# A change to a kernel

A Trainium2 kernel in raw Bass. Each change is traced through the code before it is run; then its result is given, and at the end why.

## The inputs

From the reference program:

~~~python
D_MODEL = 1024
BATCH = 1
SEQ = 256
DEPTH = 2
HEAD_DIM = 64
ROT_DIM = HEAD_DIM // 4
ROPE_THETA = 500000.0
NORM_EPS = 1e-6
NEG_INF = -1e30
Q_BLOCK = 128
NSA_HEADS = 8
NSA_GROUPS = 2
NSA_HPG = NSA_HEADS // NSA_GROUPS
CMP_LEN = 32
CMP_STRIDE = 16
CMP_HIDDEN = 256
SLC_LEN = 64
SLC_TOPN = 8
WINDOW = 256
SB_HEADS = 8
GLA_HEADS = 4
GLA_DK = 64
GLA_DV = 128
GLA_RANK = 16
GLA_TAU = 16.0
GLA_CHUNK = 64
FOX_HEADS = 8
BRANCH_WIDTH = 512
N_BRANCH = 4
D_FF = 4 * D_MODEL
NSA_QW = NSA_HEADS * HEAD_DIM
NSA_KVW = NSA_GROUPS * HEAD_DIM
SB_W = SB_HEADS * HEAD_DIM
FOX_W = FOX_HEADS * HEAD_DIM
SPLITS = (NSA_QW, NSA_KVW, NSA_KVW, NSA_KVW, NSA_KVW, NSA_KVW, NSA_KVW, NSA_HEADS * 3,
          SB_W, SB_W, SB_W,
          GLA_HEADS * GLA_DK, GLA_HEADS * GLA_DK, GLA_HEADS * GLA_DV, GLA_RANK, GLA_HEADS * GLA_DV,
          FOX_W, FOX_W, FOX_W, FOX_HEADS,
          N_BRANCH * D_MODEL)
D_IN = sum(SPLITS)
GRID_W = 64
CTX_LEN = 256
N_MIXERS = 2
GQA_HEADS = 16
def setup_inputs(seed=0):
    out = dict(first_inputs(seed))
    for name, value in second_inputs(seed + 1).items():
        if name != "x":
            out[name + "_2"] = value
    return out
def setup_inputs(seed=0):
    import zlib
    import numpy as np
    out = dict(_drawn_inputs(seed))
    spreads = {}
    factors = {'b_gate': 8.0,
     'nsa_cmp_pos_k': 8.0,
     'nsa_cmp_pos_v': 2.741,
     'gla_b_alpha': 3.336,
     'gla_norm': 6.631,
     'fox_b_f': 2.712,
     'norm_final': 2.959,
     'ctx_2': 3.538,
     'gqa_q_norm_2': 8.0,
     'gqa_k_norm_2': 8.0,
     'mla_q_norm_2': 8.0,
     'mla_kv_norm_2': 8.0}
    for name, (base, spread) in spreads.items():
        noise = np.random.default_rng([zlib.crc32(name.encode()), seed]).standard_normal(out[name].shape)
        drawn = base * np.exp(spread * noise) if base else spread * noise
        out[name] = jnp.asarray(drawn.astype(out[name].dtype))
    for name, factor in factors.items():
        out[name] = (out[name] * factor).astype(out[name].dtype)
    return out
~~~

## The kernel

This version passes the check below. Parts that the changes do not touch are left out, as marked.

~~~python
from collections import namedtuple
from contextlib import ExitStack
import numpy as np
import concourse.bass as bass
from concourse import mybir
F32, BF16, I32, U16 = mybir.dt.float32, mybir.dt.bfloat16, mybir.dt.int32, mybir.dt.uint16
F32R = mybir.dt.float32r
ACT = mybir.ActivationFunctionType
ALU = mybir.AluOpType
AX = mybir.AxisListType
P = 128
D, S, DEPTH = 1024, 256, 2
KD = D // P
TT = S // P
HD = 64
HALF_HEADS = 4
N_CMP, CMP_LEN, CMP_STRIDE, CMP_HID = 15, 32, 16, 256
N_GATE = 24
GLA_H, GLA_DV, GLA_RANK, GLA_TAU = 4, 128, 16, 16.0
FFK = 4 * D // P
# ... lines 21 to 28 left out
MLA_QK = HD + PE_DIM
ALPHA = (2.0 * DEPTH) ** 0.25
MOD_PARTS = 6
MODC = MOD_PARTS * KD
# ... lines 33 to 37 left out
ROW_MIX, ROW_FF, ROW_GATE, ROW_GLB, ROW_GLN, ROW_PEK, ROW_PEV, N_ROWS = 0, 8, 16, 48, 50, 51, 67, 83
LEVELS = [128, 0, 64, 32, 16, 8, 4, 2, 1]
SLOT = 528 * KD
N_SLOTS = 4
# ... lines 42 to 47 left out
    row, col = i[:, None], i[None, :]
# ... lines 49 to 62 left out
    end = np.arange(N_CMP) * CMP_STRIDE + CMP_LEN - 1
# ... lines 64 to 87 left out
    swap, angle = np.zeros((P, P), np.float32), np.zeros((P, S), np.float32)
    inv = (GRID_THETA ** (-np.arange(0, axis, 2, dtype=np.float32) / np.float32(axis))).astype(np.float32)
    tok = np.arange(S)
    for base in range(start, P, period):
# ... lines 92 to 99 left out
    at, parts, n = {}, [], 0
    for name, a in tables.items():
        at[name] = (n, a.shape[1])
# ... lines 103 to 107 left out
        self.banks, self.n, self.filled, self.uses = banks, len(banks), 0, 0
        self.full = sem(label + "_full")
# ... lines 110 to 113 left out
        self.pair, self.banks, self.n, self.full, self.free_sems = pair, pair.banks, pair.n, pair.full, pair.free_sems
        self.order = {name: pair.uses + i for i, name in enumerate(uses)}
# ... lines 116 to 118 left out
    def claim(self, pe, name):
        i = self.order[name]
        assert i == self.pair.filled, (name, i, self.pair.filled)
        self.pair.filled += 1
        if i >= self.n:
            pe.wait_ge(self.free_sems[i % self.n], i // self.n)
        return self.bank(name)
    def arrived(self, eng, name):
        eng.wait_ge(self.full, self.order[name] + 1)
        return self.bank(name)
    def taken(self, eng, *names):
        for name in names:
            i = self.order[name]
            eng.wait_ge(self.free_sems[i % self.n], i // self.n + 1)
    def free(self, name):
        return self.free_sems[self.order[name] % self.n]
class Weights:
    def __init__(self, sem, label, ring, slots, tiles, held, before={}):
        self.tiles, self.ring, self.slots, self.before = tiles, ring, slots, before
        self.order = {tile[0]: i for i, tile in enumerate(tiles)}
        self.loaded = [sem(f"{label}_loaded{s}") for s in range(N_SLOTS)]
        count, self.ready, self.held, self.last = [0] * N_SLOTS, [], dict(held), []
# ... lines 141 to 148 left out
    def load(self, sp, first=0, stop=None):
# ... lines 150 to 156 left out
    def arrived(self, pe, name):
        i = self.order[name]
        pe.wait_ge(self.loaded[self.slots[i]], self.ready[i])
        return self.slot(i)
class Split:
    def __init__(self, sem, label, weights, ring_low, buffers, parts, freed):
        self.weights, self.ring_low, self.buffers, self.freed, self.parts = weights, ring_low, buffers, freed, parts
        self.order = {part[0:2]: i for i, part in enumerate(parts)}
# ... lines 165 to 167 left out
        at = self.weights.order[name]
# ... lines 169 to 173 left out
    def high(self, i):
# ... lines 175 to 181 left out
    def make_low(self, nc, dve, *which):
        for i in which:
            if i < len(self.parts):
                dve.wait_ge(self.high_made, i + 1)
                nc.vector.tensor_tensor(self.part(i, True), self.part(i, False), self.high(i).bitcast(F32), ALU.subtract)\
                    .then_inc(self.cut, 1)
    def arrived(self, pe, name, which):
        i = self.order[name, which]
        pe.wait_ge(self.cut, i + 1)
        return self.high(i), self.part(i, True)
def product(nc, out, a, b, start, stop):
# ... lines 193 to 199 stand in the diff
    def __call__(self, ins):
        self.n += 1
        ins.then_inc(self.sem, 1)
        self.eng.wait_ge(self.sem, self.n)
class Carver:
    def __init__(self, whole, at=0):
        self.whole, self.at = whole, at
    def take(self, *dims):
        n = int(np.prod(dims))
        part = self.whole[:, self.at:self.at + n]
# ... lines 210 to 216 left out
def first_layer(nc, l, T, dram, out, sem, chip, prev):
    x, consts, masks = chip["x"], chip["consts"], chip["masks"]
    cos, sin, silu_c = chip["cos"], chip["sin"], chip["silu_c"]
    work = Carver(chip["work"])
    cols = work.take(N_ROWS)
# ... lines 222 to 250 left out
    yT = work.take(4 * 4, S)
# ... lines 252 to 255 left out
    stat, rstd = work.take(TT), work.take(TT)
# ... lines 257 to 265 left out
    xn = flat_y[:, 0:TT * D].rearrange("p (t d) -> p t d", t=TT)
    wk1_sb = flat_y.rearrange("p (k n) -> p k n", k=CMP_LEN // 2)
    sq = flat_y[:, TT * D:TT * D + D]
    entry = Carver(chip["work"], after_hT - KD * S)
    entry_sq = entry.take(KD, S).rearrange("p k s -> p (k s)")[:, 0:D]
    entry_xn = entry.take(TT, D)
# ... lines 272 to 276 left out
    ada_gap = fxv
# ... lines 278 to 283 left out
    hidden_low, hidden_high = rounded("hidden_low", hidden_at, FFK, S), rounded("hidden_high", hidden_at + FFK * S, FFK, S)
    hT_low = rounded("hT_low", after_hT - KD * S, KD, S)
    hT_high = [chip["hT_high"], rounded("hT_high2", after_hT, KD, S)]
# ... lines 287 to 294 left out
    x_kept = (dram["x"] if l == 0 else out).rearrange("b (t p) d -> p (b t) d", p=P)
    K = lambda name: consts[:, T["f32"][name][0]:sum(T["f32"][name])]
    M = lambda name: masks[:, T["bf16"][name][0]:sum(T["bf16"][name])]
    ident, one, eps = K("ident"), K("one"), K("eps")
# ... lines 299 to 306 left out
    NJ = len(jobs)
    PAIRS = NJ // 2
    soft_jobs = [j for j in range(NJ) if jobs[j][0] != "sb"]
# ... lines 310 to 314 left out
    ada_late = list(range(len(ada_steps), MODC // 4))
    step_fills = []
    for i in range(4 * KD):
# ... lines 318 to 320 left out
        if i - 1 in ada_steps:
            step_fills.append(f"adT{ada_steps.index(i - 1)}")
        if i in ada_steps:
            step_fills.append(f"ada{ada_steps.index(i)}")
# ... lines 325 to 331 stand in the diff
                    "fva", "fvb0", "fvb1", "fc"]
# ... lines 333 to 348 stand in the diff
    whole = (slice(None), slice(None), slice(None))
    def in_tile(name, c0, n, last):
        return name, KD, n, [(whole, w_in[:, :, c0:c0 + n])], done(last)
    down_used = sem("down_used")
    branch = dram["w_branch"][l:l + 1].rearrange("l n c d -> (l n) c d")
    def branch_tile(f):
        cols, parts = slice(256 * f, 256 * f + 256), []
        for at, n in enumerate(BRANCHES):
            k = slice(4 * at, 4 * at + 4)
            if n == 0:
                src = branch[0].rearrange("(g c d) m -> g d c m", g=2, d=HD)
# ... lines 360 to 391 left out
    tiles += [(f"down{i}", 4, D, [(whole, w_ff2[:, 4 * i:4 * i + 4, :])], (down_used, 2 * i + 2) if i < 7 else (OT.full, OT.order["down3"] + 1)) for i in range(8)]
# ... lines 393 to 399 left out
    W = Weights(sem, "w", chip["ring"], slots, tiles, prev.held, {"up1": done("wo11")})
# ... lines 401 to 415 left out
    Y = Split(sem, "in", W, chip["ring_low"], chip["ring_high"], parts, freed)
# ... lines 417 to 422 left out
    rstd_ready = sem("rstd_ready")
    xn_ready = sem("xn_ready")
# ... lines 425 to 445 left out
    sb_later = sem("sb_later")
# ... lines 447 to 456 stand in the diff
        row_load(ROW_MIX, KD, layer_of("norm_mix").rearrange("l (r p) -> (l r) p", p=P))
        row_load(ROW_FF, KD, layer_of("norm_ff").rearrange("l (r p) -> (l r) p", p=P))
        row_load(ROW_GATE, 4 * KD, layer_of("b_gate").rearrange("l (r p) -> (l r) p", p=P))
# ... lines 460 to 463 left out
    def sync(sp):
        def row_load(at, n, src):
            sp.dma_start(rows[at:at + n, :], src).then_inc(rows_in, 16)
# ... lines 467 to 469 left out
        W.load(sp, 0, 2)
        yield
# ... lines 472 to 482 stand in the diff
        sp.dma_start(w_alpha[0:GLA_RANK, :], layer_of("gla_w_alpha").rearrange("l r n -> (l r) n")).then_inc(small_in, 16)
# ... lines 484 to 491 stand in the diff
    def tensor(pe):
        def mm(out, lhsT, rhs, start, stop):
            return nc.tensor.matmul(out, lhsT, rhs, start=start, stop=stop)
# ... lines 495 to 502 stand in the diff
        def gemm(out, w, cols, t):
            for k in range(KD):
                last = product(nc, out, [part[:, k, t * P:t * P + P] for part in mixer_x], [part[:, k, cols] for part in w],
                               k == 0, k == KD - 1)
            return last
        def token_major(name, tile, first=0):
            banks = [PROJ.claim(pe, f"{name}{t}") for t in range(TT)]
            for b in range(2):
                w = Y.arrived(pe, tile, first + 256 * b)
                for t in range(TT):
                    last = gemm(banks[t][:, 256 * b:256 * b + 256], w, slice(0, 256), t)
                    if b == 1:
                        last.then_inc(PROJ.full, 1)
# ... lines 516 to 536 stand in the diff
# ... lines 537 to 539 left out
        if l == 0:
# ... lines 541 to 551 stand in the diff
        gemm_T(ps[:, S:2 * S], Y.arrived(pe, "kwg", 0), slice(0, P))
        w = Y.arrived(pe, "kvs", 0)
        gemm_T(ps[:, 0:S], w, slice(0, P)).then_inc(PROJ.full, 1)
        ps = PROJ.claim(pe, "vs")
# ... lines 556 to 558 left out
        w = Y.arrived(pe, "kwg", P)
        ps = PROJ.claim(pe, "vwg")
# ... lines 561 to 566 stand in the diff
            mm(ps[:, :], K("rot"), nsaT[:, 2 * i:2 * i + 2, :], True, True).then_inc(PT.full, 1)
        rope(0)
# ... lines 569 to 589 left out
        ps = SC.claim(pe, "kc2")
# ... lines 591 to 597 left out
        ps = SC.claim(pe, "la")
# ... lines 599 to 602 left out
        ps = SC.claim(pe, "rope_kc")
# ... lines 604 to 607 left out
        ps = SC.claim(pe, "vc2")
# ... lines 609 to 655 left out
        ps = PROJ.claim(pe, "fva")
# ... lines 657 to 685 left out
        ps = PROJ.claim(pe, "fc")
# ... lines 687 to 723 left out
        def turned(m):
            for e in range(2):
                j = 2 * m + e
                if jobs[j][0] == "sb":
# ... lines 728 to 730 left out
                    add = lambda out, neg, rhs: nc.tensor.matmul(out, K(neg), rhs, start=False, stop=True, skip_group_check=True)
# ... lines 732 to 741 left out
        def output(m):
# ... lines 743 to 762 left out
            if last_of:
                last.then_inc(OT.full, 1)
# ... lines 765 to 776 stand in the diff
            gemm_T(ps[:, 0:S], w, slice(i % 2 * P, i % 2 * P + P)).then_inc(PROJ.full, 1)
# ... lines 778 to 821 left out
        for h in range(2):
            banks = [PROJ.claim(pe, f"wo{h}{t}") for t in range(TT)]
            for b in range(2):
                w = Y.arrived(pe, f"out{h}", 4 * b)
                for t in range(TT):
# ... lines 827 to 832 left out
                    if b == 1:
# ... lines 834 to 851 stand in the diff
        downs = [SC.claim(pe, "down0"), SC.claim(pe, "down1"), OT.claim(pe, "down2"), OT.claim(pe, "down3")]
        for i in range(8):
# ... lines 854 to 868 stand in the diff
        link = chip["act_link"]
        def f(out, in_, func, **kw):
            return nc.scalar.activation(out, in_, func, **kw)
        def copy(out, in_, **kw):
            return f(out, in_, ACT.Copy, **kw)
# ... lines 874 to 892 stand in the diff
            return f(out, out, ACT.Ln, bias=one)
        def level_exp(k):
            act.wait_ge(lv_diff, k + 1)
            link(f(lv_d[:, k % 2], lv_d[:, k % 2], ACT.Abs))
            f(lv_d[:, k % 2], lv_d[:, k % 2], ACT.Exp, scale=-1.0 / GLA_TAU).then_inc(lv_exp, 1)
        def row_load(at, n, src):
            act.dma_start(rows[at:at + n, :], src).then_inc(rows_in, 16)
        if l == 0:
            load_rows(row_load)
# ... lines 902 to 926 stand in the diff
            take(name, hid_p[:, i], slice(0, CMP_HID))
        for i, name in enumerate(("hkT", "hvT")):
# ... lines 929 to 931 left out
            f(gelu_e, gelu_t, ACT.Exp, scale=-2.0 * GELU_C).then_inc(gelu_exp, 1)
            if i == 0:
                SC.taken(act, name)
        ps = PROJ.arrived(act, "ga")
# ... lines 936 to 940 left out
        ps = SC.arrived(act, "kc2")
        copy(kcT, ps[:, 0:N_CMP]).then_inc(SC.free("kc2"), 1)
        ps = SC.arrived(act, "la")
        for c in range(2):
            link(f(gla_t[:, c, :], ps[:, c * S:(c + 1) * S], ACT.Abs, bias=cols[:, ROW_GLB + c:ROW_GLB + c + 1]))
        link(f(gla_t, gla_t, ACT.Exp, scale=-1.0))
        f(gla_t, gla_t, ACT.Ln, bias=one).then_inc(la_log, 1)
        for t in range(TT):
            take(f"gv{t}", glv[:, t, :])
        ps = SC.arrived(act, "vc2")
# ... lines 951 to 974 left out
        for g in range(2):
            for i in range(2):
                ps = PT.arrived(act, f"pc{g}{i}")
                copy(pcT[g][0:N_CMP, 2 * i:2 * i + 2, :], ps[0:N_CMP, :].rearrange("p (c s) -> p c s", c=2))\
                    .then_inc(PT.free(f"pc{g}{i}"), 1)
        act.wait_ge(fox_in, 1)
        log1p_exp_neg_abs(log_f, fox_t).then_inc(fox_log, 1)
        for t in range(TT):
# ... lines 983 to 985 left out
            link(f(gl_stat[:, t], gl_stat[:, t], ACT.Ln, scale=1.0 / GLA_DV, bias=eps))
# ... lines 987 to 995 stand in the diff
                .then_inc(PROJ.free(f"g{i}"), 1)
            if i in (2, 3):
                t = i - 2
                ps = PROJ.arrived(act, f"gyT{t}")
                src = ps[:, :].rearrange("p (h s) -> p h s", h=GLA_H)
                high = copy(gla_high[:, :, t * P:(t + 1) * P], src, scale=cols[:, ROW_GLN:ROW_GLN + 1])
                copy(yT[:, 8:12, t * P:(t + 1) * P], src, scale=cols[:, ROW_GLN:ROW_GLN + 1]).then_inc(PROJ.free(f"gyT{t}"), 1)
                if t == TT - 1:
                    high.then_inc(y_rounded, 1)
# ... lines 1005 to 1061 left out
        copy(sb_high[:, :, :], yT[:, 4:8, :]).then_inc(y_rounded, 1)
        for fc in range(KD // 2):
            part = slice(2 * fc, 2 * fc + 2)
            act.wait_ge(mixed_whole, fc + 1)
            copy(mixed_high[:, part, :], mixedT[:, part, :], scale=0.5).then_inc(mixed_rounded, 1)
# ... lines 1067 to 1075 stand in the diff
            f(part, ps[:, :], ACT.Relu).then_inc(PROJ.free(f"up{i}"), 1)
# ... lines 1077 to 1080 left out
    def gpsimd(pool):
        if l > 0:
# ... lines 1083 to 1088 stand in the diff
            Y.round_high(nc, pool, i)
        pool.wait_ge(*done(f"br{BRANCHES[-1]}_{KD // 2 - 1}"))
        for i in range(2):
            X.round_high(nc, pool, i)
        pool.wait_ge(*done("wo11"))
        for i in range(2, len(halves)):
            X.round_high(nc, pool, i)
        yield
# ... lines 1097 to 1134 stand in the diff
                tok = ps[:, g * S:(g + 1) * S].rearrange("p (n b r) -> p r b n", n=16, r=2)
                for r in range(2):
                    h = slice(r * HD, (r + 1) * HD)
                    for a in range(2):
                        last = vec.tensor_tensor(blk[h, i, 8 * a:8 * a + 8, g * N_CMP:(g + 1) * N_CMP], tok[h, r, :, a:a + N_CMP],
                                                 cols[h, row + 8 * a:row + 8 * a + 8].unsqueeze(2).to_broadcast([HD, 8, N_CMP]),
# ... lines 1141 to 1146 stand in the diff
            ps = PT.arrived(dve, f"rope{i}")
            part = nsaT[:, 2 * i:2 * i + 2, :]
            turn = mix_t[:, 0, :].rearrange("p (a b) -> p a b", a=2)
            vec.tensor_tensor(turn, ps[:, :].rearrange("p (a b) -> p a b", a=2), sin2, ALU.mult)\
                .then_inc(PT.free(f"rope{i}"), 1)
            link(vec.tensor_tensor(part, part, cos2, ALU.mult))
            PT.taken(dve, f"rope{i}")
            vec.tensor_tensor(part, part, turn, ALU.add).then_inc(roped, 1)
# ... lines 1155 to 1166 left out
        ps = SC.arrived(dve, "rope_kc")
# ... lines 1168 to 1175 left out
        ps = SC.arrived(dve, "la")
# ... lines 1177 to 1211 left out
        bias = K("cmp_bias").rearrange("p (t n) -> p t n", t=TT).unsqueeze(1).to_broadcast([P, 4, TT, N_CMP])
# ... lines 1213 to 1287 left out
        def cut_y(n, c):
            dve.wait_ge(y_rounded, y_count[n, c])
            if c is None:
                if n == 2:
                    PROJ.taken(dve, "gyT1")
                part, high = slice(4 * n, 4 * n + 4), (sb_high if n == 1 else gla_high)[:, :, :]
            else:
                OT.taken(dve, f"o_{('nsa', None, None, 'fox')[n]}{c}")
                part, high = 4 * n + c, y_high[n][c]
# ... lines 1297 to 1308 left out
        def cut_mixed(fc):
            part = slice(2 * fc, 2 * fc + 2)
# ... lines 1311 to 1321 stand in the diff
                ps = PROJ.arrived(dve, name)[:, :].rearrange("p (a b) -> p a b", a=2)
                gate = gates[:, n * KD + 2 * fc:n * KD + 2 * fc + 2, :]
                mixed = mixedT[:, 2 * fc:2 * fc + 2, :]
                if q == 0:
                    vec.scalar_tensor_tensor(mixed, gate, 1.0, ps, ALU.add, ALU.mult).then_inc(PROJ.free(name), 1)
                else:
# ... lines 1328 to 1334 left out
                    vec.tensor_tensor(mixed, mixed, part, ALU.add).then_inc(mixed_ready if q < 3 else mixed_whole, 1)
# ... lines 1336 to 1340 left out
                cut_mixed(fc - 1)
# ... lines 1342 to 1352 stand in the diff
            part = slice(2 * i, 2 * i + 2)
            vec.tensor_tensor(hidden_low[:, part, :], hidden[:, part, :], hidden_high[:, part, :].bitcast(F32), ALU.subtract)\
# ... lines 1355 to 1358 left out
        for t in range(TT):
            for h in range(2):
# ... lines 1361 to 1364 left out
                vec.tensor_tensor(part, part, ps[:, :], ALU.add).then_inc(bank.free(name), 1)
# ... lines 1366 to 1375 stand in the diff
    rows = chip["rows2"]
    pos = work.take(S)
    cols, silu_c = chip["cols2"], chip["silu_c"]
    silu_t = work.take(2, KD)
    ident = consts[:, T["f32"]["ident"][0]:sum(T["f32"]["ident"])]
# ... lines 1381 to 1387 stand in the diff
        x_src = dram["x"].rearrange("b (t p) d -> p (b t) d", p=P)
        sp.dma_start(x[:, 0, :], x_src[:, 0, :]).then_inc(x_in, 16)
        sp.dma_start(consts[:, :], dram["f32_tables"]).then_inc(consts_in, 16)
        sp.dma_start(x[:, 1, :], x_src[:, 1, :]).then_inc(x_in, 16)
        yield
        def row_load(at, n, src, c0=0, width=P):
            sp.dma_start(rows[at:at + n, c0:c0 + width], src).then_inc(rows_in, 16)
# ... lines 1395 to 1404 left out
        row_load(ROW_MKN, 2, dram["mla_kv_norm_2"].rearrange("l (r p) -> (l r) p", p=P))
# ... lines 1406 to 1417 stand in the diff
        dve.wait_ge(tables_in, 16)
        link(vec.tensor_copy(angle, pos.bitcast(I32)))
# ... lines 1420 to 1426 left out
        vec.tensor_scalar(part, angle, limit, -limit, ALU.min, ALU.max).then_inc(sin_arg, 1)
        link(vec.tensor_scalar(angle, angle, float(np.pi / 2), None, ALU.add))
# ... lines 1429 to 1457 stand in the diff
    xc = work.take(TT, D)
# ... lines 1459 to 1477 left out
    before = Carver(g_turn.rearrange("p a b c -> p (a b c)"))
# ... lines 1479 to 1500 left out
    at = late + 3 * SPLIT_HALF
    hT_low, hT_high = rounded("hT_low2", TT * D, KD, 2 * S), rounded("hT_high2", at, KD, 2 * S)
    at += KD * 2 * S
    hidden = Carver(chip["work"], at).take(KD, 2 * S)
    hidden_low, hidden_high = rounded("hidden_low2", at, KD, 2 * S), rounded("hidden_high2", at + KD * 2 * S, KD, 2 * S)
    tok = [x[:, 0, :], x[:, 1, :], xc[:, 0, :], xc[:, 1, :]]
    K = lambda name: consts[:, T["f32"][name][0]:sum(T["f32"][name])]
    ident, eps = K("ident"), K("eps")
    def mod_col(i, part, k, s):
        at = ((i * MOD_PARTS + part) * KD + k) * 2 + s
        return mod[:, at:at + 1]
    NT = [4, 2]
    UNITS = [3, 2]
    LAG = [3, 2]
    PAIRS = HEADS // 2
# ... lines 1516 to 1553 left out
    PROJ = Banks(chip["proj"], proj)
    SC = Banks(chip["score"], score)
    PT = Banks(chip["turn"], turned)
    OT = Banks(chip["out"], outs)
# ... lines 1558 to 1564 left out
    def done(bank, name):
        return bank.full, bank.order[name] + 1
# ... lines 1567 to 1587 left out
        last = NT[i] - 1
# ... lines 1589 to 1602 left out
    W = Weights(sem, "w2", chip["ring"], [turn_of[n % N_SLOTS] for n in range(len(tiles))], tiles, prev.held)
# ... lines 1604 to 1622 left out
    hT_cut = sem("hT_cut2")
# ... lines 1624 to 1662 left out
    def tensor(pe):
        def mm(o, lhsT, rhs, start, stop):
            return nc.tensor.matmul(o, lhsT, rhs, start=start, stop=stop)
        def turn(o, src):
            return nc.tensor.transpose(o, src, ident)
# ... lines 1668 to 1686 left out
        def gemm_T(o, w, cols, n=2 * S, chunks=KD, src=None):
            src = hT if src is None else src
            for k in range(chunks):
                last = mm(o, w[:, k, cols], src[:, k, 0:n], k == 0, k == chunks - 1)
            return last
# ... lines 1692 to 1779 left out
        def attention(i):
            prob, turned_p = buffers(i)[0:2]
            U = UNITS[i]
# ... lines 1783 to 1875 left out
    def scalar(act):
        f = nc.scalar.activation
        link = chip["act_link"]
        def copy(o, src, **kw):
            return f(o, src, ACT.Copy, **kw)
        def modulate(i, name, t, part, high=None):
# ... lines 1882 to 1942 left out
        def attention(i):
            prob, turned_p, yT = buffers(i)[0:3]
            U = UNITS[i]
# ... lines 1946 to 1981 left out
        f(nf_stat, nf_stat, ACT.Sqrt, scale=1.0 / D, bias=eps).then_inc(nf_scale, 1)
# ... lines 1983 to 2014 left out
        link = chip["dve_link"]
        vec = nc.vector
# ... lines 2017 to 2025 left out
        def modulate(i, name, t, part, high=None):
# ... lines 2027 to 2036 left out
        def residual(t, h, banks, name, keep=ALPHA):
# ... lines 2038 to 2201 left out
    def gpsimd(pool):
# ... lines 2203 to 2228 left out
                                  m_kpe[HD:MLA_QK, :].unsqueeze(1).to_broadcast([PE_DIM, 4, 2 * S])).then_inc(k_copied, 1)
# ... lines 2230 to 2236 stand in the diff
            return ctx.enter_context(nc.sbuf_tensor(name, shape, dt))
        names = []
        def sem(name):
            names.append(name)
            return ctx.enter_context(nc.semaphore(f"{name}_{len(names)}"))
        n_f32 = dram["f32_tables"].shape[1]
        n_bf16 = dram["bf16_tables"].shape[1]
        chip = {"consts": sb("consts", [P, n_f32]), "masks": sb("masks", [P, n_bf16], BF16),
                }
        at = nc.sbuf_base
# ... lines 2247 to 2251 left out
        at = nc.sbuf_base
        x = sb("x_sb", [P, TT, D])
        chip["hT_high"] = nc.alloc_sbuf_tensor_at("hT_high", [P, KD, S], F32R, offset=at)
        cos, sin = sb("cos", [P, S]), sb("sin", [P, S])
        chip.update(x=x[:, :, :], cos=cos[:, :], sin=sin[:, :])
        chip["mod"] = sb("mod", [P, DEPTH * 2 * MODC])
# ... lines 2258 to 2272 left out
        layers = [first]
# ... lines 2274 to 2280 stand in the diff
        with nc.Block() as block:
# ... lines 2282 to 2302 left out
def kernel(**inputs):
# ... lines 2304 to 2315 left out
    for name, a in arrays.items():
        dram[name] = nc.dram_tensor(name, a.shape, mybir.dt.from_np(a.dtype), kind="ExternalInput").ap()
# ... lines 2318 to 2321 left out
~~~

## The check

Each version is built for the chip and then run in the instruction-level simulator with its race detector on. The run must end, and the outputs must be finite and agree with the reference within bounds. A version can fail by a data race, a semaphore race, a deadlock, NaN or inf, wrong values, a read of memory that it has not written, or a refusal by the build. The simulator fills memory that was never written with NaN and refuses most reads of bytes that still belong to an earlier tile.

## Change 1, to the kernel above

~~~diff
--- before.py
+++ after.py
@@ -193,7 +193,7 @@
     nc.tensor.matmul(out, a[0], b[1], start=start, stop=False)
     nc.tensor.matmul(out, a[1], b[0], start=False, stop=False)
     return nc.tensor.matmul(out, a[0], b[0], start=False, stop=stop)
-Programs = namedtuple("Programs", "sync tensor scalar vector gpsimd x_done held mod_done idle")
+Programs = namedtuple("Programs", "sync tensor scalar vector gpsimd x_done held mod_done idle tables")
 class Chain:
     def __init__(self, eng, sem):
         self.eng, self.sem, self.n = eng, sem, 0
@@ -325,7 +325,7 @@
     needed = [(4 * i - 3, "gate", i) for i in range(KD)] + [(i, "ada", n) for n, i in enumerate(ada_steps)]
     step_tiles = [(kind, n) for _, kind, n in sorted(needed)]
     LV = [f"lv{n}_{par}" for n in range(len(LEVELS)) for par in range(2)]
-    proj_uses = (["params"] + [f"xT{c}" for c in range(4)]
+    proj_uses = (["params"] + [f"xT1{c}" for c in range(2)]
                  + ["q0", "q1", "kc", "vc", "kskw", "vs", "vwg"]
                  + ["gq", "gk", "hk", "hv", "ga", "gg0", "gg1", "gv0", "gv1"]
                  + ["sq0", "sq1", "sk0", "sk1", "sv0", "sv1", "fq0", "fq1", "fk0", "fk1",
@@ -333,16 +333,18 @@
                  + step_fills
                  + [f"br{n}_{f}" for f in range(KD // 2) for n in BRANCHES]
                  + [f"wo{h}{t}" for h in range(2) for t in range(TT)]
-                 + [f"ada{n}" for n in ada_late] + [f"yT{c}" for c in range(4)] + [f"adT{n}" for n in ada_late]
+                 + [f"ada{n}" for n in ada_late] + [f"yT1{c}" for c in range(2)]
                  + [f"up{i}" for i in range(FFK // 2)])
     PROJ = Banks(chip["proj"], proj_uses)
     SC = Banks(chip["score"], ["hkT", "hvT", "kc2", "la", "rope_kc", "vc2", "cmp0", "cmp1"] + [f"s{j}" for j in range(NJ)] + ["down0", "down1"])
     PT = Banks(chip["turn"],
-               [f"rope{i}" for i in range(3)] + LV + [f"pc{g}{i}" for g in range(2) for i in range(2)]
-               + [f"p{j}" for j in soft_jobs])
+               [f"xT0{c}" for c in range(2)] + [f"rope{i}" for i in range(3)] + LV
+               + [f"pc{g}{i}" for g in range(2) for i in range(2)] + [f"p{j}" for j in soft_jobs]
+               + [f"yT0{c}" for c in range(2)])
     OT = Banks(chip["out"],
                ["go0", "go1"] + [f"o_{k}{c}" for c in range(HALF_HEADS) for k in ("nsa", "fox", "sb")]
-               + ["down2", "down3"])
+               + [f"adT{n}" for n in ada_late] + ["down2", "down3"])
+    TURN = (PT, PROJ)
     def done(name):
         return PROJ.full, PROJ.order[name] + 1
     w_in = dram["w_in"][l:l + 1].rearrange("l (k p) n -> p (l k) n", p=P)
@@ -447,10 +449,10 @@
     mix_gate = sem("mix_gate")
     mixed_ready = sem("mixed_ready")
     wk1_in = sem("wk1_in")
-    x_saved, x_back = sem("x_saved"), sem("x_back")
+    x_saved, x_back = [sem(f"x_saved{t}") for t in range(TT * l)], sem("x_back")
     y_rounded, y_cut = sem("y_rounded"), sem("y_cut")
     mixed_whole, mixed_rounded, mixed_cut = sem("mixed_whole"), sem("mixed_rounded"), sem("mixed_cut")
-    hT_rounded = sem("hT_rounded")
+    hT_rounded, hT_cut = sem("hT_rounded"), sem("hT_cut")
     hidden_squared = sem("hidden_squared")
     hidden_ready = sem("hidden_ready")
     def load_rows(row_load):
@@ -472,11 +474,13 @@
         if l > 0:
             for t in range(TT):
                 prev.x_done(sp, t)
-                sp.dma_start(x_kept[:, t, :], x[:, t, :]).then_inc(x_saved, 16)
+                sp.dma_start(x_kept[:, t, :], x[:, t, :]).then_inc(x_saved[t], 16)
         W.load(sp, 2, 3)
         yield
+        yield
+        yield
         back_at = W.order["branch3"]
-        sp.wait_ge(*done("xT3"))
+        sp.wait_ge(*done("xT11"))
         sp.dma_start(wk1_sb, wk1).then_inc(wk1_in, 16)
         sp.dma_start(wk2, layer_of("nsa_cmp_wk2").rearrange("l (k p) n -> p (l k) n", p=P)).then_inc(small_in, 16)
         sp.dma_start(wv2, layer_of("nsa_cmp_wv2").rearrange("l (k p) n -> p (l k) n", p=P)).then_inc(small_in, 16)
@@ -484,8 +488,8 @@
         sp.dma_start(fox_b, layer_of("fox_b_f").partition_broadcast(P).rearrange("p l h -> p (l h)")).then_inc(small_in, 16)
         W.load(sp, 3, back_at)
         sp.wait_ge(*done("g31"))
-        if l > 0:
-            sp.wait_ge(x_saved, TT * 16)
+        for saved in x_saved:
+            sp.wait_ge(saved, 16)
         sp.dma_start(x, x_kept).then_inc(x_back, 16)
         W.load(sp, back_at)
         yield
@@ -495,8 +499,10 @@
         def turn(out, src):
             return nc.tensor.transpose(out, src, ident[0:src.shape[0], 0:src.shape[0]])
         mixer_x = (hT_high[0], hT_low)
-        def gemm_T(out, w, cols):
+        def gemm_T(out, w, cols, arrived=None):
             for k in range(KD):
+                if arrived is not None:
+                    arrived(k)
                 last = product(nc, out, [part[:, k, cols] for part in w], [part[:, k, :] for part in mixer_x],
                                k == 0, k == KD - 1)
             return last
@@ -516,21 +522,26 @@
                         yield t
                 if b == 0:
                     last.then_inc(half_used, 1)
-        def pair(name, tile, which):
+        def pair(name, tile, which, arrived=None):
             w = Y.arrived(pe, tile, 256 * which)
             ps = PROJ.claim(pe, name)
             for k in range(2):
-                last = gemm_T(ps[:, k * S:(k + 1) * S], w, slice(k * P, k * P + P))
+                last = gemm_T(ps[:, k * S:(k + 1) * S], w, slice(k * P, k * P + P), arrived if k == 0 else None)
             last.then_inc(PROJ.full, 1)
-        def turn_x(name, ready, xn):
+        def turn_x(name, t, ready, xn):
             pe.wait_ge(xn_ready, ready)
-            for c in range(4):
-                ps = PROJ.claim(pe, f"{name}{c}")
-                for k in range(2):
-                    for t in range(TT):
-                        last = turn(ps[:, (2 * k + t) * P:(2 * k + t + 1) * P],
-                                    xn[:, t, (2 * c + k) * P:(2 * c + k + 1) * P])
-                last.then_inc(PROJ.full, 1)
+            for c in range(2):
+                ps = TURN[t].claim(pe, f"{name}{t}{c}")
+                for k in range(4):
+                    last = turn(ps[:, k * P:(k + 1) * P], xn[:, t, (4 * c + k) * P:(4 * c + k + 1) * P])
+                last.then_inc(TURN[t].full, 1)
+        def columns(name, base):
+            def arrived(k):
+                if k % 4 < 3:
+                    pe.wait_ge(hT_cut, base + k - k // 4 + 1)
+                else:
+                    PROJ.taken(pe, f"{name}1{k // 4}")
+            return arrived
         def thin(ps, thin_T, w, chunks):
             for k in range(chunks):
                 rows_of = slice(k % 4 * THIN, k % 4 * THIN + THIN)
@@ -541,11 +552,12 @@
             prev.idle(pe)
         turn(PROJ.claim(pe, "params")[:, 0:N_ROWS], rows[0:N_ROWS, :]).then_inc(PROJ.full, 1)
         yield
-        turn_x("xT", TT, entry_xn)
-        yield
-        PROJ.taken(pe, "xT2", "xT3")
+        for t in range(TT):
+            turn_x("xT", t, t + 1, entry_xn)
+        yield
         for i in range(2):
-            pair(f"q{i}", f"q{i}", 0)
+            pair(f"q{i}", f"q{i}", 0, columns("xT", 0) if i == 0 else None)
+        yield
         for i, name in enumerate(("kc", "vc")):
             pair(name, "cmp", i)
         ps = PROJ.claim(pe, "kskw")
@@ -561,6 +573,7 @@
         for t in range(TT):
             last = gemm(ps[:, t * 152:(t + 1) * 152], w, slice(0, 152), t)
         last.then_inc(PROJ.full, 1)
+        yield
         def rope(i):
             ps = PT.claim(pe, f"rope{i}")
             PROJ.taken(pe, ("q0", "q1", "kskw")[i])
@@ -765,12 +778,12 @@
         def ada(n):
             w = W.arrived(pe, f"ada{n}")
             thin(PROJ.claim(pe, f"ada{n}"), silu_c, w, KD).then_inc(PROJ.full, 1)
-        def turn_ada(n, src):
-            ps = PROJ.claim(pe, f"adT{n}")
+        def turn_ada(n, src, banks=PROJ):
+            ps = banks.claim(pe, f"adT{n}")
             PROJ.taken(pe, f"ada{n}")
             for c in range(4):
                 last = mm(ps[:, 2 * c:2 * c + 2], src[:, c * P:(c + 1) * P], K("sum4")[:, 0:2], True, True)
-            last.then_inc(PROJ.full, 1)
+            last.then_inc(banks.full, 1)
         def filler(i):
             w = Y.arrived(pe, f"gate{i // 4}", i % 4 // 2 * 256)
             ps = PROJ.claim(pe, f"g{i}")
@@ -834,18 +847,22 @@
                         last.then_inc(PROJ.full, 1)
                 if b == 0:
                     last.then_inc(half_used, 1)
+        for t, n in enumerate(ada_late):
+            ada(n)
+            if t == 0:
+                turn_x("yT", 0, TT + 1, xn)
+        turn_x("yT", 1, TT + 2, xn)
         for n in ada_late:
-            ada(n)
-        turn_x("yT", 2 * TT, xn)
-        for n in ada_late:
-            turn_ada(n, ada_gap[:, n % 2, :])
-        PROJ.taken(pe, "yT2", "yT3")
+            turn_ada(n, ada_gap[:, n % 2, :], OT)
+        arrived = columns("yT", 6)
         for i in range(8):
             for b in range(2):
                 w = X.arrived(pe, f"up{i}", b)
                 ps = PROJ.claim(pe, f"up{2 * i + b}")
                 for c in range(2):
                     for k in range(KD):
+                        if i == 0 and b == 0 and c == 0:
+                            arrived(k)
                         last = product(nc, ps[:, c * S:(c + 1) * S], [part[:, k, c * P:(c + 1) * P] for part in w],
                                        [part[:, k, :] for part in (hT_high[1], hT_low)], k == 0, k == KD - 1)
                 last.then_inc(PROJ.full, 1)
@@ -854,15 +871,16 @@
             for b in range(2):
                 w = X.arrived(pe, f"down{i}", b)
                 pe.wait_ge(hidden_ready, 2 * i + b + 1)
-                for k in range(2):
+                end = 4 * i + 2 * b + 1 == FFK - 1
+                order = [(t, k) for t in range(TT) for k in range(2)] if end else [(t, k) for k in range(2) for t in range(TT)]
+                for t, k in order:
                     c = 4 * i + 2 * b + k
-                    for t in range(TT):
-                        for h in range(2):
-                            last = product(nc, downs[2 * t + h][:, :], [part[:, c, t * P:(t + 1) * P] for part in (hidden_high, hidden_low)],
-                                           [part[:, k, 512 * h:512 * h + 512] for part in w], c == 0, c == FFK - 1)
-                            if c == FFK - 1:
-                                last.then_inc((SC, OT)[t].full, 1)
-                if c < FFK - 1:
+                    for h in range(2):
+                        last = product(nc, downs[2 * t + h][:, :], [part[:, c, t * P:(t + 1) * P] for part in (hidden_high, hidden_low)],
+                                       [part[:, k, 512 * h:512 * h + 512] for part in w], c == 0, c == FFK - 1)
+                        if c == FFK - 1:
+                            last.then_inc((SC, OT)[t].full, 1)
+                if not end:
                     last.then_inc(down_used, 1)
         yield
     def scalar(act):
@@ -874,19 +892,20 @@
         def take(name, out, in_=slice(None), **kw):
             ps = PROJ.arrived(act, name)
             copy(out, ps[:, in_], **kw).then_inc(PROJ.free(name), 1)
-        def row_scale(ready, sq, table=True):
+        def row_scale(ready, sq, table=True, between=lambda t: None):
             if table:
                 link(f(rstd, eps.to_broadcast([P, TT]), ACT.Sqrt))
             for t in range(TT):
                 ready(t)
                 link(f(sq, x[:, t, :], ACT.Square, accum_out=stat[:, t:t + 1]))
-            f(rstd, stat, ACT.Sqrt, scale=1.0 / D, bias=eps).then_inc(rstd_ready, 1)
-        def take_hT(name, row, high):
-            for c in range(4):
-                ps = PROJ.arrived(act, f"{name}{c}")
-                for k in range(2):
-                    copy(high[:, 2 * c + k, :], ps[:, k * S:k * S + S], scale=cols[:, row + 2 * c + k:row + 2 * c + k + 1])\
-                        .then_inc(hT_rounded, 1)
+                f(rstd[:, t:t + 1], stat[:, t:t + 1], ACT.Sqrt, scale=1.0 / D, bias=eps).then_inc(rstd_ready, 1)
+                between(t)
+        def take_hT(name, row, high, c, t):
+            ps = TURN[t].arrived(act, f"{name}{t}{c}")
+            for k in range(4):
+                at = row + 4 * c + k
+                copy(high[:, 4 * c + k, t * P:(t + 1) * P], ps[:, k * P:(k + 1) * P], scale=cols[:, at:at + 1])\
+                    .then_inc(hT_rounded, 1)
         def log1p_exp_neg_abs(out, in_):
             link(f(out, in_, ACT.Abs))
             link(f(out, out, ACT.Exp, scale=-1.0))
@@ -902,25 +921,32 @@
             prev.idle(act)
         link(f(rstd, eps.to_broadcast([P, TT]), ACT.Sqrt))
         yield
-        row_scale(lambda t: prev.x_done(act, t), entry_sq, False)
-        ps = PROJ.arrived(act, "params")
-        copy(cols[:, 0:ROW_GATE], ps[:, 0:ROW_GATE])
-        copy(cols[:, ROW_GATE:ROW_GLB], ps[:, ROW_GATE:ROW_GLB], scale=0.5)
-        copy(cols[:, ROW_GLN:ROW_GLN + 1], ps[:, ROW_GLN:ROW_GLN + 1], scale=0.5)
-        copy(cols[:, ROW_GLB:ROW_GLN], ps[:, ROW_GLB:ROW_GLN])
-        copy(cols[:, ROW_PEK:N_ROWS], ps[:, ROW_PEK:N_ROWS]).then_inc(PROJ.free("params"), 1)
+        def take_cols(t):
+            if t > 0:
+                return
+            ps = PROJ.arrived(act, "params")
+            copy(cols[:, 0:ROW_GATE], ps[:, 0:ROW_GATE])
+            copy(cols[:, ROW_GATE:ROW_GLB], ps[:, ROW_GATE:ROW_GLB], scale=0.5)
+            copy(cols[:, ROW_GLN:ROW_GLN + 1], ps[:, ROW_GLN:ROW_GLN + 1], scale=0.5)
+            copy(cols[:, ROW_GLB:ROW_GLN], ps[:, ROW_GLB:ROW_GLN])
+            copy(cols[:, ROW_PEK:N_ROWS], ps[:, ROW_PEK:N_ROWS]).then_inc(PROJ.free("params"), 1)
+        row_scale(lambda t: prev.x_done(act, t), entry_sq, False, take_cols)
         PROJ.taken(act, "params")
-        if l > 0:
-            act.wait_ge(x_saved, TT * 16)
-        take_hT("xT", ROW_MIX, hT_high[0])
+        for c in range(2):
+            if l > 0:
+                act.wait_ge(x_saved[c], 16)
+            for t in range(TT):
+                take_hT("xT", ROW_MIX, hT_high[0], c, t)
         yield
         for i in range(2):
             take(f"q{i}", nsaT[:, 2 * i:2 * i + 2, :].rearrange("p a b -> p (a b)"), scale=HD ** -0.5)
+        yield
         take("kskw", nsaT[:, 4:6, :].rearrange("p a b -> p (a b)"))
         take("vs", vs.rearrange("p a b -> p (a b)"), slice(0, S))
         ps = PROJ.arrived(act, "vwg")[:, 0:TT * 152].rearrange("p (t n) -> p t n", t=TT)
         copy(vw, ps[:, :, 0:P])
         f(g_nsa, ps[:, :, P:152], ACT.Exp, scale=-1.0).then_inc(PROJ.free("vwg"), 1)
+        yield
         take("gq", glq.rearrange("p a b -> p (a b)"), scale=HD ** -0.5)
         take("gk", glk.rearrange("p a b -> p (a b)"))
         for i, name in enumerate(("hk", "hv")):
@@ -987,9 +1013,9 @@
             f(gl_rstd[:, t], gl_stat[:, t], ACT.Exp, scale=-0.5).then_inc(gl_scale, 1)
         ps = PROJ.arrived(act, "fc")
         copy(fox_row[0:8, :], ps[0:8, 0:S]).then_inc(PROJ.free("fc"), 1)
-        def take_mod(n):
-            ps = PROJ.arrived(act, f"adT{n}")
-            copy(chip["mod"][:, l * (2 * MODC) + 8 * n:l * (2 * MODC) + 8 * n + 8], ps[:, 0:8]).then_inc(PROJ.free(f"adT{n}"), 1)
+        def take_mod(n, banks=PROJ):
+            ps = banks.arrived(act, f"adT{n}")
+            copy(chip["mod"][:, l * (2 * MODC) + 8 * n:l * (2 * MODC) + 8 * n + 8], ps[:, 0:8]).then_inc(banks.free(f"adT{n}"), 1)
         def filler(i):
             ps = PROJ.arrived(act, f"g{i}")
             f(gates[:, i, :], ps[:, 0:S], ACT.Tanh, scale=0.5, bias=cols[:, ROW_GATE + i:ROW_GATE + i + 1])\
@@ -1067,9 +1093,11 @@
         row_scale(lambda t: PROJ.taken(act, f"wo0{t}", f"wo1{t}"), sq)
         for n in ada_late:
             take(f"ada{n}", ada_gap[:, n % 2, :])
-        take_hT("yT", ROW_FF, hT_high[1])
+        for c in range(2):
+            for t in range(TT):
+                take_hT("yT", ROW_FF, hT_high[1], c, t)
         for n in ada_late:
-            take_mod(n)
+            take_mod(n, OT)
         for i in range(FFK // 2):
             ps = PROJ.arrived(act, f"up{i}")
             part = hidden[:, 2 * i:2 * i + 2, :].rearrange("p a b -> p (a b)")
@@ -1083,6 +1111,8 @@
             pool.wait_ge(*prev.held[N_SLOTS - 1])
         for i in range(2):
             Y.round_high(nc, pool, i)
+        yield
+        yield
         yield
         yield
         for i in range(2, len(parts)):
@@ -1097,38 +1127,45 @@
     def vector(dve):
         link = chip["dve_link"]
         vec = nc.vector
-        def norm(count, xn):
+        def norm(t, count, xn):
             dve.wait_ge(rstd_ready, count)
-            link(vec.reciprocal(rstd, rstd))
-            for t in range(TT):
-                vec.tensor_scalar(xn[:, t, :], x[:, t, :], rstd[:, t:t + 1], None, ALU.mult).then_inc(xn_ready, 1)
+            link(vec.reciprocal(rstd[:, t:t + 1], rstd[:, t:t + 1]))
+            vec.tensor_scalar(xn[:, t, :], x[:, t, :], rstd[:, t:t + 1], None, ALU.mult).then_inc(xn_ready, 1)
         def sigmoid(e):
             link(vec.tensor_scalar_add(e, e, 1.0))
             link(vec.reciprocal(e, e))
-        def low_bits(name, row, high):
-            base = KD * (high is hT_high[1])
-            for c in range(KD // 2):
-                ps = PROJ.arrived(dve, f"{name}{c}")
-                dve.wait_ge(hT_rounded, base + 2 * c + 2)
-                for k in range(2):
-                    last = vec.scalar_tensor_tensor(hT_low[:, 2 * c + k, :], ps[:, k * S:k * S + S],
-                                                    cols[:, row + 2 * c + k:row + 2 * c + k + 1],
-                                                    high[:, 2 * c + k, :].bitcast(F32), ALU.mult, ALU.subtract)
-                last.then_inc(PROJ.free(f"{name}{c}"), 1)
+        def low_bits(name, row, high, c):
+            base = TT * KD * (high is hT_high[1])
+            for t in range(TT):
+                ps = TURN[t].arrived(dve, f"{name}{t}{c}")
+                for k in range(4):
+                    dve.wait_ge(hT_rounded, base + (TT * c + t) * 4 + k + 1)
+                    at, part = row + 4 * c + k, slice(t * P, (t + 1) * P)
+                    last = vec.scalar_tensor_tensor(hT_low[:, 4 * c + k, part], ps[:, k * P:(k + 1) * P], cols[:, at:at + 1],
+                                                    high[:, 4 * c + k, part].bitcast(F32), ALU.mult, ALU.subtract)
+                    if k == 3:
+                        last.then_inc(TURN[t].free(f"{name}{t}{c}"), 1)
+                    elif t == TT - 1:
+                        last.then_inc(hT_cut, 1)
         if l > 0:
             Y.make_low(nc, dve, 0, 1)
         yield
-        norm(1, entry_xn)
-        low_bits("xT", ROW_MIX, hT_high[0])
-        if l == 0:
-            Y.make_low(nc, dve, 0, 1)
+        for t in range(TT):
+            norm(t, t + 1, entry_xn)
+        for c in range(2):
+            low_bits("xT", ROW_MIX, hT_high[0], c)
+            if l == 0:
+                Y.make_low(nc, dve, c)
         yield
         link(vec.memset(att[:, :, 0:2].rearrange("p a b c d -> p a (b c d)"), 0.0))
         link(vec.memset(blk[:, :, :, 2 * N_CMP:THIN], 0.0))
+        Y.make_low(nc, dve, 2, 3)
+        yield
         for i, name in enumerate(("kc", "vc")):
             if i == 0:
                 PROJ.taken(dve, "params")
-            Y.make_low(nc, dve, *(((2, 3), (4,))[i]))
+            else:
+                Y.make_low(nc, dve, 4)
             ps = PROJ.arrived(dve, name)
             row = (ROW_PEK, ROW_PEV)[i]
             for g in range(2):
@@ -1141,6 +1178,9 @@
                                                  ALU.add)
             last.then_inc(PROJ.free(name), 1)
         Y.make_low(nc, dve, 5, 6, 7, 8)
+        yield
+        if l == 0:
+            prev.tables(dve)
         cos2 = cos.unsqueeze(1).to_broadcast([P, 2, S])
         sin2 = sin.unsqueeze(1).to_broadcast([P, 2, S])
         for i in range(3):
@@ -1311,11 +1351,10 @@
             dve.wait_ge(mixed_rounded, fc + 1)
             vec.scalar_tensor_tensor(mixed_low[:, part, :], mixedT[:, part, :], 0.5, mixed_high[:, part, :].bitcast(F32),
                                      ALU.mult, ALU.subtract).then_inc(mixed_cut, 1)
-        def add_out(h):
-            for t in range(TT):
-                ps = PROJ.arrived(dve, f"wo{h}{t}")
-                part = x[:, t, 512 * h:512 * h + 512]
-                vec.tensor_tensor(part, part, ps[:, :], ALU.add).then_inc(PROJ.free(f"wo{h}{t}"), 1)
+        def add_out(h, t):
+            ps = PROJ.arrived(dve, f"wo{h}{t}")
+            part = x[:, t, 512 * h:512 * h + 512]
+            vec.tensor_tensor(part, part, ps[:, :], ALU.add).then_inc(PROJ.free(f"wo{h}{t}"), 1)
         for fc in range(KD // 2):
             for q, n in enumerate(BRANCHES):
                 name = f"br{n}_{fc}"
@@ -1342,11 +1381,15 @@
         cut_mixed(KD // 2 - 1)
         Y.make_low(nc, dve, OUT_CUT + 2)
         dve.wait_ge(x_back, 16)
-        add_out(0)
+        for t in range(TT):
+            add_out(0, t)
         Y.make_low(nc, dve, OUT_CUT + 3)
-        add_out(1)
-        norm(2, xn)
-        low_bits("yT", ROW_FF, hT_high[1])
+        add_out(1, 0)
+        norm(0, TT + 1, xn)
+        add_out(1, 1)
+        norm(1, TT + 2, xn)
+        for c in range(2):
+            low_bits("yT", ROW_FF, hT_high[1], c)
         X.make_low(nc, dve, 0, 1, 2, 3)
         for i in range(FFK // 2):
             dve.wait_ge(hidden_squared, i + 1)
@@ -1366,10 +1409,10 @@
     def x_done(eng, t):
         (SC, OT)[t].taken(eng, f"down{2 * t}", f"down{2 * t + 1}")
     def mod_done(eng):
-        PROJ.taken(eng, f"adT{ada_late[-1]}")
+        OT.taken(eng, f"adT{ada_late[-1]}")
     def idle(eng):
         eng.wait_ge(*done(f"up{FFK // 2 - 1}"))
-    return Programs(sync, tensor, scalar, vector, gpsimd, x_done, W.held, mod_done, idle)
+    return Programs(sync, tensor, scalar, vector, gpsimd, x_done, W.held, mod_done, idle, None)
 def prologue(nc, T, dram, sem, chip):
     x, consts, masks, cos, sin = (chip[n] for n in ("x", "consts", "masks", "cos", "sin"))
     work = Carver(chip["work"], 26952)
@@ -1381,7 +1424,7 @@
     angle, turns, part = work.take(S), work.take(S), work.take(S)
     tables_in, x_in = sem("tables_in"), sem("x_in")
     sin_arg, cos_arg = sem("sin_arg"), sem("cos_arg")
-    consts_in, masks_in = sem("consts_in"), sem("masks_in")
+    consts_in, masks_in, tables_made = sem("consts_in"), sem("masks_in"), sem("tables_made")
     rows_in = sem("rows2_in")
     OT = Banks(chip["out"], ["rows2"])
     def sync(sp):
@@ -1406,12 +1449,15 @@
         sp.dma_start(masks[:, :], dram["bf16_tables"]).then_inc(masks_in, 16)
     def tensor(pe):
         yield
+        yield
+        yield
         pe.wait_ge(rows_in, 9 * 16)
         nc.tensor.transpose(OT.claim(pe, "rows2")[:, 0:N_ROWS2], rows[0:N_ROWS2, :], ident[0:N_ROWS2, 0:N_ROWS2])\
             .then_inc(OT.full, 1)
     def vector(dve):
         link = chip["dve_link"]
         vec = nc.vector
+        yield
         yield
         link(vec.memset(silu_c, 0.0))
         inv = consts[:, T["f32"]["inv_freq"][0]:T["f32"]["inv_freq"][0] + 1]
@@ -1429,29 +1475,34 @@
         link(vec.tensor_scalar(turns, angle, float(np.pi), float(-2 * np.pi), ALU.is_gt, ALU.mult))
         link(vec.tensor_tensor(angle, angle, turns, ALU.add))
         vec.tensor_scalar(angle, angle, limit, -limit, ALU.min, ALU.max).then_inc(cos_arg, 1)
+        yield
+        dve.wait_ge(masks_in, 16)
         OT.taken(dve, "rows2")
-        dve.wait_ge(masks_in, 16)
         link(vec.tensor_scalar_add(silu_t, silu_t, 1.0))
         link(vec.reciprocal(silu_t, silu_t))
         vec.tensor_tensor(silu_c[:, :, 0:2].rearrange("p k s -> p s k"), silu_t,
                           cols[:, ROW_C:N_ROWS2].rearrange("p (s k) -> p s k", s=2), ALU.mult)
     def scalar(act):
         yield
+        yield
+        act.wait_ge(sin_arg, 1)
+        nc.scalar.activation(sin, part, ACT.Sin)
+        act.wait_ge(cos_arg, 1)
+        nc.scalar.activation(cos, angle, ACT.Sin).then_inc(tables_made, 1)
+        yield
         ps = OT.arrived(act, "rows2")
         nc.scalar.activation(cols, ps[:, 0:N_ROWS2], ACT.Copy)
         nc.scalar.activation(silu_t, ps[:, ROW_C:N_ROWS2].rearrange("p (s k) -> p s k", s=2), ACT.Exp, scale=-1.0)\
             .then_inc(OT.free("rows2"), 1)
-        act.wait_ge(sin_arg, 1)
-        nc.scalar.activation(sin, part, ACT.Sin)
-        act.wait_ge(cos_arg, 1)
-        nc.scalar.activation(cos, angle, ACT.Sin)
     def gpsimd(pool):
         yield
     def x_done(eng, t):
         eng.wait_ge(x_in, 16 * (t + 1))
     def idle(eng):
         eng.wait_ge(consts_in, 16)
-    return Programs(sync, tensor, scalar, vector, gpsimd, x_done, {}, None, idle)
+    def tables(eng):
+        eng.wait_ge(tables_made, 1)
+    return Programs(sync, tensor, scalar, vector, gpsimd, x_done, {}, None, idle, tables)
 def second_block(nc, T, dram, out, sem, chip, prev):
     x, consts, mod, cols2 = chip["x"], chip["consts"], chip["mod"], chip["cols2"]
     work = Carver(chip["work"])
@@ -2230,7 +2281,7 @@
         highs(1, 0, 3)
         norm_rows(1, 1, ln_count[1, 0, NT[1] - 1])
         highs(1, 3, own)
-    return Programs(sync, tensor, scalar, vector, gpsimd, None, None, None, None)
+    return Programs(sync, tensor, scalar, vector, gpsimd, None, None, None, None, None)
 def build(nc, T, dram, out):
     with ExitStack() as ctx:
         def sb(name, shape, dt=F32):
@@ -2274,7 +2325,7 @@
         for l in range(DEPTH):
             layers.append(first_layer(nc, l, T, dram, out, sem, chip, layers[-1]))
         phases = layers + [second_block(nc, T, dram, out, sem, chip, layers[-1])]
-        stages = [0, 1, 1, 0, 1, 2, 1, 2, 2, 3, 2, 3]
+        stages = [0, 1, 1, 0, 1, 0, 1, 0, 1, 2, 1, 2, 2, 2, 2, 3, 2, 3]
         def run(programs):
             for n in stages:
                 next(programs[n], None)
~~~

### Trace

1. The hunks in order.
   - `Programs` gains `tables`.
   - PROJ uses lose `xT0..3`, `yT0..3` and the late `adT`. They gain `xT10, xT11, yT10, yT11`.
   - PT gains `xT00, xT01` in front and `yT00, yT01` behind. OT gains the late `adT` before `down2`.
   - `x_saved` becomes one semaphore per t, and `hT_cut` is new.
   - sync, tensor, scalar, vector and gpsimd get two more yields.
   - `gemm_T` and `pair` take a per-k wait. `turn_x` and `norm` go per token tile.
   - `row_scale` increments per t and calls `take_cols` between. `take_hT` and `low_bits` go per (c, t).
   - The late `adT` moves to OT. The last down step runs t outermost.
   - `add_out` and `norm` interleave. The prologue splits into more segments with `tables_made`. `stages` grows.

2. Do the segment counts match? The new `stages` holds phase 0 four times, phases 1 and 2 six times each, phase 3 twice. The old list had 2, 4, 4, 2. Tensor in a layer yields after params, after `turn_x`, after q, after `vwg` and at the end: five yields, six segments. Sync and gpsimd show two added yields each, scalar one after q and one after `vwg`, vector one after `make_low(2, 3)` and one after `make_low(5..8)`. The prologue's tensor has three yields, so its transpose lands in segment 3. The counts agree.

3. Does the delayed prologue leave cos and sin unordered? DVE raises `sin_arg` and `cos_arg` in prologue segment 2. ACT makes both tables there, with `tables_made` on the later one. DVE runs `prev.tables(dve)` before rope in layer 0 segment 4. For rows2, PE transposes after `vwg`, ACT reads after its `vwg` take, DVE waits in prologue segment 3. No engine has an earlier instruction that needs a later one of these. The work offsets of that scratch against `nsaT` and `blk` are left out; the prologue's base of 26952 is not changed. Closed as far as the printed lines go.

4. Does `hT_high` overwrite x too soon? `chip["hT_high"]` is allocated at x's own offset, 2048 floats each. Chunks 0..3 cover `x[:, 0]`, chunks 4..7 cover `x[:, 1]`. ACT goes (c,t) = (0,0), (0,1), (1,0), (1,1). At (0,0), `xT00` follows `xn_ready` 1, so the `x[:, 0]` norm read is finished. Before (1,0), ACT has passed `xT10`, which follows `xn_ready` 2. The saves are covered by `act.wait_ge(x_saved[c], 16)`, one semaphore per DMA. The overlay is safe.

5. Do the counts close? `hT_rounded` receives 16 per pass. DVE waits `base + (TT * c + t) * 4 + k + 1`: c=0,t=0,k=0 gives 1; c=1,t=0,k=2 gives 11; the last gives 16; the second pass starts at base 16, giving 17. `hT_cut` rises only at t=1, k<3: 3 per c, 6 per pass. `columns` waits 1, 2, 3, `xT10`, 4, 5, 6, `xT11`, then base 6 for yT. `rstd_ready` and `xn_ready` run 1, 2 on entry and 3, 4 later. Consistent.

6. Can the second norm deadlock? DVE order: `add_out(1, 0)`, `norm(0, 3)`, `add_out(1, 1)`, `norm(1, 4)`. ACT's t=0 square needs `wo00` and `wo10` taken, both earlier on DVE. PE's `ada` claims need `wo` frees, and `turn_x("yT", 0)` needs `xn_ready` 3. The claim orders match the lists: ada, `yT10`, `yT11`, up on PROJ; `p{j}`, `yT00`, `yT01` on PT; o, adT, `down2`, `down3` on OT. There is no cycle.

7. Does `norm(0)` write `xn` while `wo11` still runs? `xn` lies in the first 2048 floats of yT. The wo matmuls read the mixed halves, which are written while later branches still read yT, so the two must already be separate. On entry for l=1, `entry_xn` from `after_hT` overlays `hT_high2`, whose readers on PE, the ups, precede the downs. Closed.

8. Does the reordered last down step keep its sums? At i=7, b=1, order is (t0: c=30, 31), (t1: c=30, 31). Each bank still gets `stop` at c=31, SC.full rises twice, then OT.full twice. `down_used` ends at 15 while the tiles wait for at most 14. Fine.

9. Who reads a turned bank, and when? ACT reads bank `xT00` four times:
   `copy(high[:, 4 * c + k, t * P:(t + 1) * P], ps[:, k * P:(k + 1) * P], ...).then_inc(hT_rounded, 1)`.
   DVE reads the same bank in `vec.scalar_tensor_tensor(hT_low[:, 4 * c + k, part], ps[:, k * P:(k + 1) * P], ...)`, with the wait inside the k loop. A turned tile is 4 × 128 fp32 = 2048 bytes, one whole bank, on all 128 partitions.

10. Is DVE's first read ordered after ACT's last read of that bank? Before the change, DVE waited `base + 2 * c + 2`, both ACT copies of bank c, so the engines never met in one bank. Now, at c=0, t=0, k=0, DVE waits for `hT_rounded` ≥ 1. ACT goes straight on to k=1, `ps[:, 128:256]`, with no wait between, while DVE starts `ps[:, 0:128]` in the same bank. The same holds for k=1 and k=2, for all four banks of a pass, in both passes and layers; only k=3 is ordered.

11. Is that harmless because both only read and the columns differ? The Trainium skill's PSUM page says otherwise: a ScalarE read with a VectorE read on one bank and quadrant raises a collision even for disjoint columns, with wrong data for the readers, and it asks for guarding by bank and quadrant. The per-increment ACT copies paired with the old bank-wide wait fit that rule. Nothing printed separates these accesses. Whether the detector reports read against read is not stated by the code.

12. Weighing: stages, counts, the x overlay, claims and reuse close on printed lines. The open point is ACT and DVE in one PSUM bank, first at `xT00` of layer 0. The forecast is a PSUM bank conflict reported as a data race; the remaining doubt is whether two reads are checked.

Verdict before the run: it fails with a data race (chance of passing: 45 in 100).

### Result

The version failed with a data race.

~~~text
PsumBankConflict: PSUM bank conflict (core 0): DVE READ(bank4) and the earlier Activation READ(bank4) both use PSUM bank 4, partitions 0-31, and nothing orders them: the earlier instruction is Activation instruction #21 and engine DVE is only synchronized with Activation instructions through #18.
Prior Instruction I-14917 : ACT Activation out=[dt.float32r@hT_high_55_set+768:[[2048, 128], [1, 128]]] in=[dt.float32@bank4_set+384:[[512, 128], [1, 128]], 0, dt.float32@work_set+3:[[30336, 128], [1, 1]], 0] func=ActivationFunctionType.Copy  update:S[hT_rounded_68]++1
Current Instruction I-17344 : DVE TensorScalarPtr wait:S[hT_rounded_68]>=1 out=[dt.float32r@hT_low_62_set:[[2048, 128], [1, 128]]] in=[dt.float32@bank4_set:[[512, 128], [1, 128]], dt.float32@work_set:[[30336, 128], [1, 1]], dt.float32@hT_high_55_set:[[2048, 128], [1, 128]]] op0=AluOpType.mult reverse0=False op1=AluOpType.subtract reverse1=False apply_transpose=False is_tensor_scalar_addr=False is_scalar_tensor_tensor=True is_tensor_tensor_scan=False negate_second_output=False 
~~~

## Trying a fix

Step 10 of the trace found this. Bank4 is `xT00`: DVE's k=0 read waits for `hT_rounded` >= 1, which covers Activation #18, while #21 is the k=3 copy at column 384, three copies later. DVE must wait for all four copies of its bank.

~~~diff
--- before.py
+++ after.py
@@ -1139,6 +1139,6 @@
             for t in range(TT):
                 ps = TURN[t].arrived(dve, f"{name}{t}{c}")
+                dve.wait_ge(hT_rounded, base + (TT * c + t + 1) * 4)
                 for k in range(4):
-                    dve.wait_ge(hT_rounded, base + (TT * c + t) * 4 + k + 1)
                     at, part = row + 4 * c + k, slice(t * P, (t + 1) * P)
                     last = vec.scalar_tensor_tensor(hT_low[:, 4 * c + k, part], ps[:, k * P:(k + 1) * P], cols[:, at:at + 1],
~~~

DVE now waits for 4, 8, 12 and 16, then 20 to 32 in the second pass, so ACT has finished with each turned bank before DVE reads it. ACT's copies of a bank need no DVE read of that bank, and the counts still end at 32, so no cycle appears. The order of `hT_cut` and the frees is unchanged. The doubt left is a later fault that this early stop hid, such as the prologue's scratch living longer beside layer 0. Chance of passing: 77 in 100.

The patched version passed the check.

The run confirms that one wait for all four of ACT's copies clears the conflict, in simulation only, since the patched version was not run on a chip. The patch cures the fault and keeps the split per token tile. It gives up the overlap inside one turned bank: DVE no longer cuts slice k while ACT copies the later slices. The feared later fault over the prologue's scratch did not appear.

## Why change 1 failed

The rule that decides the case is on the Trainium skill's PSUM page: two engines on one bank and quadrant must be ordered, reads against reads and disjoint columns included. Before the change, DVE's wait in `low_bits` counted both ACT copies of a bank, and that protected these reads. A chip could be harmed too, where the two reads overlap in time: the page measured ScalarE reads with VectorE reads raising `PSUM_COLLISION` and mostly returning wrong data.

The trace in hindsight. Steps 9 to 11 decided it and hold. The result settles the doubt of steps 11 and 12, whether the detector reports two reads: it does.

Step 5's counts recompute correctly, 16 rises of `hT_rounded` and 6 of `hT_cut` per pass, yet they test only reachability; step 10 supplied the ordering. Step 3 rested on left-out work offsets and said so. Step 7's "must already be separate" is an inference about buffers whose allocation is not printed. The patched version keeps the rest of the change, so the stages, claims and x overlay raised no complaint there.

To carry over. When a wait for all of one engine's reads of a PSUM bank is split into per-slice waits, check whether that engine is still reading other columns of the bank when the second engine starts; on trn2 accesses by two different engines to one bank and quadrant at the same time collide, two reads included.
